# A change to a kernel

A Trainium2 kernel in Tile. Each change is traced through the code before it is run; then its result is given, and at the end why.

## The inputs

From the reference program:

~~~python
D_MODEL = 1024
BATCH = 1
SEQ = 256
DEPTH = 2
D_FF = 2816
EPS = 1e-6
Q_BLOCK = 128
NEG_INF = -1e30
MLA_HEADS = 8
MLA_NOPE_DIM = 64
MLA_ROPE_DIM = 32
MLA_V_DIM = 64
MLA_Q_RANK = 256
MLA_KV_RANK = 128
ROPE_BASE = 10000.0
DIFF_HEADS = 8
DIFF_HEAD_DIM = 32
POOL_WINDOWS = (2, 4, 8, 16)
POOL_GROUP = 128
POOL_WIDTH = POOL_GROUP * len(POOL_WINDOWS)
N_BRANCH = 3
BRANCH_WIDTH = 512
DIFF_QK = DIFF_HEADS * 2 * DIFF_HEAD_DIM
DIFF_V = DIFF_HEADS * 2 * DIFF_HEAD_DIM
GATE_WIDTH = N_BRANCH * D_MODEL
IN_SPLITS = (MLA_Q_RANK, MLA_KV_RANK, MLA_ROPE_DIM, DIFF_QK, DIFF_QK, DIFF_V, POOL_WIDTH, GATE_WIDTH)
IN_WIDTH = sum(IN_SPLITS)
kernel_name = "hybrid_mla_diffattn_pool_macaron"
~~~

The reference program's inputs, by name, type and shape:

~~~text
x: float32 [1, 256, 1024]
positions: int32 [1, 256]
ffn1_norm: float32 [2, 1024]
ffn1_w_gate: float32 [2, 1024, 2816]
ffn1_w_up: float32 [2, 1024, 2816]
ffn1_w_down: float32 [2, 2816, 1024]
mix_norm: float32 [2, 1024]
w_in: float32 [2, 1024, 5536]
mla_q_norm: float32 [2, 256]
mla_w_uq: float32 [2, 256, 768]
mla_kv_norm: float32 [2, 128]
mla_w_ukv: float32 [2, 128, 1024]
diff_lambda_q1: float32 [2, 32]
diff_lambda_k1: float32 [2, 32]
diff_lambda_q2: float32 [2, 32]
diff_lambda_k2: float32 [2, 32]
diff_subln: float32 [2, 64]
pool_w: float32 [2, 4, 128, 128]
pool_b: float32 [2, 4, 128]
pool_scale: float32 [2, 512]
w_branch: float32 [2, 3, 512, 1024]
w_out: float32 [2, 1024, 1024]
ffn2_norm: float32 [2, 1024]
ffn2_w_gate: float32 [2, 1024, 2816]
ffn2_w_up: float32 [2, 1024, 2816]
ffn2_w_down: float32 [2, 2816, 1024]
final_norm: float32 [1024]
~~~

## The kernel

This version passes the check below.

~~~python
import math
from contextlib import ExitStack
import numpy as np
import concourse.bass as bass
import concourse.tile as tile
from concourse import mybir
from concourse.masks import make_identity
from concourse._compat import with_exitstack
F32 = mybir.dt.float32
F32R = mybir.dt.float32r
I32 = mybir.dt.int32
AF = mybir.ActivationFunctionType
ALU = mybir.AluOpType
AX = mybir.AxisListType
P = 128
D = 1024
S = 256
DEPTH = 2
DFF = 2816
EPS = 1e-6
KD = D // P
KF = DFF // P
NH = 8
ROPE_HALF = 16
MLA_SCALE = 96.0 ** -0.5
DIFF_SCALE = 32.0 ** -0.5
NEG = -1e30
C_CQ, C_DQ, C_DK, C_DV, C_P, C_G = 0, 416, 928, 1440, 1952, 2464
SM_F1, SM_MX, SM_F2, SM_QN, SM_KVN, SM_SUB, SM_PB, SM_PS, SM_N = 0, 8, 16, 24, 26, 27, 28, 32, 36
SM_INV = SM_N * DEPTH
SM_RC = SM_INV + ROPE_HALF
SM_DS = SM_RC + 64
SM_SL = SM_DS + 4
SM_W = SM_SL + NH
def ffn_chunks():
    c = 0
    while c < DFF:
        n = min(512, DFF - c)
        yield c, n
        c += n
def plan():
    tiles = []
    def add(name, layer, k, nk, c, nc_):
        tiles.append((name, layer, k, nk, c, nc_))
    def ffn(layer, pre):
        for c, n in ffn_chunks():
            step = 4 if n == 512 else 8
            for w in ("gate", "up"):
                for k in range(0, KD, step):
                    add(f"{pre}_w_{w}", layer, k, step, c, n)
        for half in range(2):
            for k in range(0, KF, 4):
                add(f"{pre}_w_down", layer, k, min(4, KF - k), half * 512, 512)
    for l in range(DEPTH):
        ffn(l, "ffn1")
        for c, n in ((C_CQ, 416), (C_P, 512), (C_DQ, 512)):
            for k in (0, 4):
                add("w_in", l, k, 4, c, n)
        add("mla_w_uq", l, 0, 2, 0, 768)
        add("ukv", l, 0, 1, 0, 1024)
        for c in (C_DK, C_DV):
            for k in (0, 4):
                add("w_in", l, k, 4, c, 512)
        add("pool", l, 0, 4, 0, 128)
        for half in range(2):
            for i in range(3):
                for k in (0, 4):
                    add("w_in", l, k, 4, C_G + i * D + half * 512, 512)
        for half in range(2):
            for i in (2, 0, 1):
                add(f"w_branch{i}", l, 0, 4, half * 512, 512)
        for half in range(2):
            for k in (0, 4):
                add("w_out", l, k, 4, half * 512, 512)
        ffn(l, "ffn2")
    return tiles
@with_exitstack
def trunk(ctx, tc, x, positions, wall, small, lamrow, fnorm, out):
    nc = tc.nc
    offs, off = {}, 0
    for t in plan():
        offs[t] = off
        off += P * t[3] * t[5]
    const = ctx.enter_context(tc.tile_pool(name="const", bufs=1))
    wp = ctx.enter_context(tc.tile_pool(name="wp", bufs=3))
    s8 = ctx.enter_context(tc.tile_pool(name="s8", bufs=1))
    tp = ctx.enter_context(tc.tile_pool(name="tp", bufs=2))
    sp = ctx.enter_context(tc.tile_pool(name="sp", bufs=4))
    pa = ctx.enter_context(tc.tile_pool(name="pa", bufs=4, space=bass.MemoryType.PSUM))
    pt = ctx.enter_context(tc.tile_pool(name="pt", bufs=3, space=bass.MemoryType.PSUM))
    po = ctx.enter_context(tc.tile_pool(name="po", bufs=1, space=bass.MemoryType.PSUM))
    def acc():
        return pa.tile([P, 512], F32, tag="acc", name="acc")
    def trp():
        return pt.tile([P, 512], F32, tag="tr", name="tr")
    def big(shape, dt, name):
        return s8.tile(shape, dt, tag="s8", name=name, bufs=7)
    def big2(shape, dt, name):
        return s8.tile(shape, dt, tag="y", name=name, bufs=3)
    h = const.tile([P, 2, D], F32, name="h")
    ident = const.tile([P, P], F32, name="ident")
    sm = const.tile([P, SM_W], F32, name="sm")
    mhalf = const.tile([P, 16], F32, name="mhalf")
    def load_x(n):
        for t in range(2):
            nc.sync.dma_start(out=h[:, t, n * 512:(n + 1) * 512], in_=x[t * P:(t + 1) * P, n * 512:(n + 1) * 512])
    load_x(0)
    nc.scalar.dma_start(out=sm, in_=small)
    make_identity(nc, ident)
    nc.vector.memset(mhalf, -0.5)
    def col(l, at, n=1):
        return sm[:, l * SM_N + at:l * SM_N + at + n]
    def wsrc(spec):
        _, _, _, nk, _, n = spec
        return wall[offs[spec]:offs[spec] + P * nk * n].rearrange("(p k n) -> p k n", p=P, k=nk)
    def wraw(spec):
        raw = wp.tile([P, spec[3], spec[5]], F32, tag="raw", name="raw")
        nc.sync.dma_start(out=raw, in_=wsrc(spec))
        return raw
    def wsplit(spec):
        _, _, _, nk, _, n = spec
        raw = wp.tile([P, nk, n], F32, tag="raw", name="raw")
        hi = wp.tile([P, nk, n], F32R, tag="hi", name="hi")
        lo = wp.tile([P, nk, n], F32R, tag="lo", name="lo")
        first = offs[spec] < 2 * P * 2048
        step = 1 if first else nk
        for k in range(0, nk, step):
            ks = slice(k, k + step)
            nc.sync.dma_start(out=raw[:, ks], in_=wsrc(spec)[:, ks])
            if offs[spec] == 0 and k == 1:
                load_x(1)
        fl = lambda a: a.rearrange("p k n -> p (k n)")
        rawf, hif, lof = fl(raw), fl(hi), fl(lo)
        step = n if first else nk * n // 2
        for k in range(0, nk * n, step):
            ks = slice(k, k + step)
            nc.scalar.copy(out=hif[:, ks], in_=rawf[:, ks])
            nc.vector.tensor_tensor(out=lof[:, ks], in0=rawf[:, ks], in1=hif[:, ks].bitcast(F32), op=ALU.subtract)
        return hi, lo
    def mm3(ps, lh, ll, rh, rl, start, stop):
        nc.tensor.matmul(ps, lhsT=lh, rhs=rh, start=start, stop=False)
        nc.tensor.matmul(ps, lhsT=lh, rhs=rl, start=False, stop=False)
        nc.tensor.matmul(ps, lhsT=ll, rhs=rh, start=False, stop=stop)
    def gemm_tokens(specs, xh, xl, n, before=None):
        ps = [acc(), acc()]
        last = specs[-1][2] + specs[-1][3] - 1
        for i, spec in enumerate(specs):
            wh, wl = wsplit(spec)
            if before and i == len(specs) - 1:
                before()
            order = [(j, t) for j in range(spec[3]) for t in range(2)]
            if i == len(specs) - 1:
                order.sort(key=lambda jt: jt[1])
            for j, t in order:
                k = spec[2] + j
                if True:
                    tk = slice(t * P, (t + 1) * P)
                    mm3(ps[t][:, :n], xh(k)[:, tk], xl(k)[:, tk], wh[:, j, :], wl[:, j, :], k == 0, k == last)
        return ps
    def rsqrt_mean(dst, src, n):
        nc.vector.tensor_scalar(out=dst, in0=src, scalar1=1.0 / n, scalar2=EPS, op0=ALU.mult, op1=ALU.add)
        nc.gpsimd.tensor_tensor(out=dst, in0=dst, in1=mhalf[:, :dst.shape[1]], op=ALU.pow)
    class Norm:
        def __init__(self, l, at):
            self.l, self.at, self.second = l, at, False
            self.hi = big([P, KD, S], F32R, "uhi")
            self.lo = big([P, KD, S], F32R, "ulo")
            self.ss = sp.tile([P, 2, 2], F32, tag="ss", name="ss", bufs=2)
        def half(self, n, squares=True):
            for j in range(2):
                ps = trp()
                for i in range(2):
                    k = n * 4 + j * 2 + i
                    for t in range(2):
                        nc.tensor.transpose(
                            out=ps[:, (i * 2 + t) * P:(i * 2 + t + 1) * P],
                            in_=h[:, t, k * P:(k + 1) * P], identity=ident)
                for i in range(2):
                    k = n * 4 + j * 2 + i
                    g = col(self.l, self.at + k)
                    src = ps[:, i * S:(i + 1) * S]
                    nc.scalar.activation(out=self.hi[:, k, :], in_=src, func=AF.Identity, scale=g)
                    nc.vector.scalar_tensor_tensor(
                        out=self.lo[:, k, :], in0=src, scalar=g, in1=self.hi[:, k, :].bitcast(F32),
                        op0=ALU.mult, op1=ALU.subtract)
            if squares:
                self.squares(n)
        def squares(self, n):
            if self.second:
                for t in range(2):
                    sq = tp.tile([P, 512], F32, tag="C", name="sq")
                    hs = h[:, t, n * 512:(n + 1) * 512]
                    nc.gpsimd.tensor_tensor(out=sq, in0=hs, in1=hs, op=ALU.mult)
                    nc.vector.tensor_reduce(out=self.ss[:, n, t:t + 1], in_=sq, axis=AX.X, op=ALU.add)
                return
            for t in range(2):
                sq = tp.tile([P, 512], F32, tag="C", name="sq")
                nc.scalar.activation(out=sq, in_=h[:, t, n * 512:(n + 1) * 512], func=AF.Square,
                                     accum_out=self.ss[:, n, t:t + 1])
        def factor(self):
            self.r = sp.tile([P, 2], F32, tag="r", name="r", bufs=2)
            nc.vector.tensor_tensor(out=self.r, in0=self.ss[:, 0, :], in1=self.ss[:, 1, :], op=ALU.add)
            rsqrt_mean(self.r, self.r, D)
        def xh(self, k):
            return self.hi[:, k, :]
        def xl(self, k):
            return self.lo[:, k, :]
    def split_evac(hi, lo, src, scale=None):
        if scale is None:
            nc.scalar.copy(out=hi, in_=src)
            nc.vector.tensor_tensor(out=lo, in0=src, in1=hi.bitcast(F32), op=ALU.subtract)
        else:
            nc.scalar.activation(out=hi, in_=src, func=AF.Identity, scale=scale)
            nc.vector.scalar_tensor_tensor(out=lo, in0=src, scalar=scale, in1=hi.bitcast(F32),
                                           op0=ALU.mult, op1=ALU.subtract)
    def ffn(l, pre, u, following, midway=None):
        ghi = [big([P, 8, S], F32R, "ghi") for _ in range(3)]
        glo = [big2([P, 8, S], F32R, "glo") for _ in range(3)]
        for c, n in ffn_chunks():
            if c == 1024 and midway:
                midway(u.r)
            step = 4 if n == 512 else 8
            ks = range(0, KD, step)
            pg = gemm_tokens([(f"{pre}_w_gate", l, k, step, c, n) for k in ks], u.xh, u.xl, n,
                             (lambda: u.half(1, False)) if u.second else None)
            if c == 0:
                if u.second:
                    u.squares(0)
                    u.squares(1)
                    u.second = False
                u.factor()
            sg = [tp.tile([P, 512], F32, tag="B", name="sg") for _ in range(2)]
            for t in range(2):
                nc.scalar.activation(out=sg[t][:, :n], in_=pg[t][:, :n], func=AF.Silu, scale=u.r[:, t:t + 1])
            pu = gemm_tokens([(f"{pre}_w_up", l, k, step, c, n) for k in ks], u.xh, u.xl, n)
            g = [tp.tile([P, 512], F32, tag="A", name="g", bufs=4) for _ in range(2)]
            for t in range(2):
                nc.vector.scalar_tensor_tensor(out=g[t][:, :n], in0=pu[t][:, :n], scalar=u.r[:, t:t + 1],
                                               in1=sg[t][:, :n], op0=ALU.mult, op1=ALU.mult)
            for j in range(0, n // P, 2):
                ps = trp()
                for i in range(2):
                    for t in range(2):
                        nc.tensor.transpose(out=ps[:, (i * 2 + t) * P:(i * 2 + t + 1) * P],
                                            in_=g[t][:, (j + i) * P:(j + i + 1) * P], identity=ident)
                k = c // P + j
                split_evac(ghi[k // 8][:, k % 8:k % 8 + 2, :].rearrange("p k s -> p (k s)"),
                           glo[k // 8][:, k % 8:k % 8 + 2, :].rearrange("p k s -> p (k s)"), ps)
        nxt = following() if following else None
        for half in range(2):
            pd = gemm_tokens([(f"{pre}_w_down", l, k, min(4, KF - k), half * 512, 512) for k in range(0, KF, 4)],
                             lambda k: ghi[k // 8][:, k % 8, :], lambda k: glo[k // 8][:, k % 8, :], 512)
            for t in range(2):
                hs = h[:, t, half * 512:(half + 1) * 512]
                nc.vector.scalar_tensor_tensor(out=hs, in0=pd[t], scalar=0.5, in1=hs, op0=ALU.mult, op1=ALU.add)
            if nxt:
                nxt.half(half)
            elif l == DEPTH - 1 and pre == "ffn2":
                last_half(half)
        return nxt
    cosk = const.tile([P, 2, ROPE_HALF], F32, name="cosk")
    sink = const.tile([P, 2, ROPE_HALF], F32, name="sink")
    cosq = const.tile([P, 2, ROPE_HALF], F32, name="cosq")
    sinq = const.tile([P, 2, ROPE_HALF], F32, name="sinq")
    mask = const.tile([P, S], F32, name="mask")
    ndist = const.tile([P, 2, S], F32, name="ndist")
    neglam = const.tile([P, DEPTH], F32, name="neglam")
    subc = const.tile([P, DEPTH], F32, name="subc")
    groups = [(0, range(p, NH, 2), P) for p in range(2)]
    groups += [(1, range(p + 4 * j, p + 4 * j + 4, 2), S) for j in range(2) for p in range(2)]
    def tables(after):
        pi = sp.tile([P, 2], I32, tag="pi", name="pi", bufs=1)
        pr = tp.tile([P, S], I32, tag="C", name="pr")
        nc.gpsimd.tensor_copy(out=pi, in_=after)
        nc.gpsimd.tensor_copy(out=pr[:, :2], in_=after)
        nc.scalar.dma_start(out=pi, in_=positions.rearrange("b (t p) -> (b p) t", p=P))
        nc.scalar.dma_start(out=pr, in_=positions.broadcast_to([P, S]))
        part = big([P, 2, 2, S], F32, "part")
        ci = sp.tile([P, 2, 2], I32, tag="ci", name="ci", bufs=1)
        cf = sp.tile([P, 2, 2], F32, tag="cf", name="cf", bufs=1)
        ri = tp.tile([P, 2, S], I32, tag="C", name="ri")
        rf = tp.tile([P, 2, S], F32, tag="B", name="rf")
        for src, di, df in ((pi, ci, cf), (pr, ri, rf)):
            nc.vector.tensor_scalar(out=di[:, 0, :], in0=src, scalar1=12, scalar2=None, op0=ALU.arith_shift_right)
            nc.vector.tensor_scalar(out=di[:, 1, :], in0=src, scalar1=4095, scalar2=None, op0=ALU.bitwise_and)
            nc.vector.tensor_copy(out=df, in_=di)
        for t in range(2):
            nc.vector.tensor_scalar(out=part[:, t, 0, :], in0=rf[:, 0, :], scalar1=cf[:, 0, t:t + 1], scalar2=4096.0,
                                    op0=ALU.subtract, op1=ALU.mult)
            nc.vector.tensor_scalar(out=part[:, t, 1, :], in0=rf[:, 1, :], scalar1=cf[:, 1, t:t + 1], scalar2=None,
                                    op0=ALU.subtract)
            nc.vector.tensor_tensor(out=part[:, t, 0, :], in0=part[:, t, 0, :], in1=part[:, t, 1, :], op=ALU.add)
            nc.vector.scalar_tensor_tensor(out=ndist[:, t, :], in0=part[:, t, 0, :], scalar=-1.0, in1=part[:, t, 0, :],
                                           op0=ALU.mult, op1=ALU.min)
            nc.gpsimd.affine_select(out=ndist[:, t, :], in_=ndist[:, t, :], compare_op=ALU.is_ge, fill=-1e33,
                                    base=t * P, pattern=[[-1, S]], channel_multiplier=1)
        nc.gpsimd.memset(mask, 0.0)
        nc.gpsimd.affine_select(out=mask, in_=mask, compare_op=ALU.is_ge, fill=NEG,
                                base=P, pattern=[[-1, S]], channel_multiplier=1)
        pf = sp.tile([P, 2], F32, tag="pf", name="pf", bufs=1)
        nc.vector.tensor_copy(out=pf, in_=pi)
        ang = sp.tile([P, 2, ROPE_HALF], F32, tag="ang", name="ang", bufs=1)
        kk = sp.tile([P, 2, ROPE_HALF], F32, tag="kk", name="kk", bufs=1)
        for t in range(2):
            nc.vector.tensor_scalar(out=ang[:, t, :], in0=sm[:, SM_INV:SM_INV + ROPE_HALF], scalar1=pf[:, t:t + 1],
                                    scalar2=None, op0=ALU.mult)
        nc.vector.tensor_scalar(out=kk, in0=ang, scalar1=1.0 / (2.0 * math.pi), scalar2=12582912.0,
                                op0=ALU.mult, op1=ALU.add)
        nc.vector.tensor_scalar(out=kk, in0=kk, scalar1=-12582912.0, scalar2=None, op0=ALU.add)
        rest = 2.0 * math.pi
        for bits in (5, 13, 21, 40):
            c = math.floor(rest * 2.0 ** bits) / 2.0 ** bits if bits < 40 else rest
            rest -= c
            nc.vector.scalar_tensor_tensor(out=ang, in0=kk, scalar=-c, in1=ang, op0=ALU.mult, op1=ALU.add)
        lim = 3.1415925
        nc.vector.tensor_scalar(out=ang, in0=ang, scalar1=lim, scalar2=-lim, op0=ALU.min, op1=ALU.max)
        nc.scalar.activation(out=sink, in_=ang, func=AF.Sin)
        nc.scalar.activation(out=kk, in_=ang, func=AF.Abs)
        nc.vector.tensor_scalar(out=kk, in0=kk, scalar1=-1.0, scalar2=math.pi / 2, op0=ALU.mult, op1=ALU.add)
        nc.scalar.activation(out=cosk, in_=kk, func=AF.Sin)
        nc.vector.tensor_scalar(out=sinq, in0=sink, scalar1=MLA_SCALE, scalar2=None, op0=ALU.mult)
        nc.vector.tensor_scalar(out=cosq, in0=cosk, scalar1=MLA_SCALE, scalar2=None, op0=ALU.mult)
        lr = tp.tile([P, DEPTH, 4, 32], F32, tag="C", name="lr")
        nc.scalar.dma_start(out=lr.rearrange("p l f d -> p (l f d)"), in_=lamrow.broadcast_to([P, DEPTH * P]))
        lpr = tp.tile([P, DEPTH, 2, 32], F32, tag="C", name="lpr")
        nc.vector.tensor_tensor(out=lpr, in0=lr[:, :, 0::2, :], in1=lr[:, :, 1::2, :], op=ALU.mult)
        le = sp.tile([P, DEPTH, 2], F32, tag="le", name="le", bufs=1)
        nc.vector.tensor_reduce(out=le, in_=lpr, axis=AX.X, op=ALU.add)
        nc.scalar.activation(out=le, in_=le, func=AF.Exp)
        for l in range(DEPTH):
            li = 0.8 - 0.6 * math.exp(-0.3 * l)
            nc.vector.tensor_tensor(out=neglam[:, l:l + 1], in0=le[:, l, 1:2], in1=le[:, l, 0:1], op=ALU.subtract)
            nc.vector.tensor_scalar(out=neglam[:, l:l + 1], in0=neglam[:, l:l + 1], scalar1=-li, scalar2=None, op0=ALU.add)
            nc.vector.tensor_scalar(out=subc[:, l:l + 1], in0=col(l, SM_SUB), scalar1=1.0 - li, scalar2=None, op0=ALU.mult)
    def rope(eng, dst1, dst2, x1, x2, cos, sin, shape, out_shape=None):
        tmp = [sp.tile(shape, F32, tag="rt", name="rt", bufs=4) for _ in range(4)]
        eng.tensor_tensor(out=tmp[0], in0=x1, in1=cos, op=ALU.mult)
        eng.tensor_tensor(out=tmp[1], in0=x2, in1=sin, op=ALU.mult)
        eng.tensor_tensor(out=tmp[2], in0=x2, in1=cos, op=ALU.mult)
        eng.tensor_tensor(out=tmp[3], in0=x1, in1=sin, op=ALU.mult)
        b = [t.broadcast_to(out_shape) if out_shape else t for t in tmp]
        eng.tensor_tensor(out=dst1, in0=b[0], in1=b[1], op=ALU.subtract)
        eng.tensor_tensor(out=dst2, in0=b[2], in1=b[3], op=ALU.add)
    def mixing(l, u, following):
        wi = lambda c, n: [("w_in", l, k, 4, c, n) for k in (0, 4)]
        ps = gemm_tokens(wi(C_CQ, 416), u.xh, u.xl, 416)
        u.factor()
        dg = tp.tile([P, 2, P], F32, tag="C", name="dg")
        for t in range(2):
            nc.vector.tensor_scalar(out=dg[:, t, :], in0=ident, scalar1=u.r[:, t:t + 1], scalar2=None, op0=ALU.mult)
        prb = trp()
        nc.tensor.matmul(prb[:, :S], lhsT=ones, rhs=dg.rearrange("p t q -> p (t q)"), start=True, stop=True)
        rb = tp.tile([P, S], F32, tag="rb", name="rb", bufs=1)
        nc.vector.tensor_copy(out=rb, in_=prb[:, :S])
        sq2 = sp.tile([P, 2, 2], F32, tag="sq2", name="sq2", bufs=2)
        r2 = sp.tile([P, 2], F32, tag="r2", name="r2", bufs=2)
        nc.vector.tensor_tensor(out=r2, in0=u.r, in1=u.r, op=ALU.mult)
        for t in range(2):
            for i, (a, b) in enumerate(((0, 256), (256, 384))):
                sq = tp.tile([P, 512], F32, tag="C", name="sq")
                nc.scalar.activation(out=sq[:, :b - a], in_=ps[t][:, a:b], func=AF.Square,
                                     accum_out=sq2[:, t, i:i + 1])
            nc.vector.tensor_scalar(out=sq2[:, t, :], in0=sq2[:, t, :], scalar1=r2[:, t:t + 1], scalar2=None, op0=ALU.mult)
        nc.vector.tensor_scalar(out=sq2[:, :, 0], in0=sq2[:, :, 0], scalar1=1.0 / 256, scalar2=EPS, op0=ALU.mult, op1=ALU.add)
        nc.vector.tensor_scalar(out=sq2[:, :, 1], in0=sq2[:, :, 1], scalar1=1.0 / 128, scalar2=EPS, op0=ALU.mult, op1=ALU.add)
        sq2f = sq2.rearrange("p t i -> p (t i)")
        nc.gpsimd.tensor_tensor(out=sq2f, in0=sq2f, in1=mhalf[:, :4], op=ALU.pow)
        cs = []
        for t in range(2):
            nc.vector.tensor_scalar(out=sq2[:, t, :], in0=sq2[:, t, :], scalar1=u.r[:, t:t + 1], scalar2=None, op0=ALU.mult)
            c = tp.tile([P, 512], F32, tag="B", name="c")
            nc.vector.tensor_scalar(out=c[:, :256], in0=ps[t][:, :256], scalar1=sq2[:, t, 0:1], scalar2=None, op0=ALU.mult)
            nc.vector.tensor_scalar(out=c[:, 256:384], in0=ps[t][:, 256:384], scalar1=sq2[:, t, 1:2], scalar2=None, op0=ALU.mult)
            kr = sp.tile([P, 32], F32, tag="kr", name="kr", bufs=2)
            nc.vector.tensor_scalar(out=kr, in0=ps[t][:, 384:416], scalar1=u.r[:, t:t + 1], scalar2=None, op0=ALU.mult)
            krr = c[:, 384:512].rearrange("p (r d) -> p r d", r=4)
            rope(nc.gpsimd, krr[:, :, :16], krr[:, :, 16:], kr[:, :16], kr[:, 16:], cosk[:, t, :], sink[:, t, :], [P, 1, 16], [P, 4, 16])
            cs.append(c)
        cTh = tp.tile([P, 3, S], F32R, tag="cTh", name="cTh", bufs=1)
        cTl = tp.tile([P, 3, S], F32R, tag="cTl", name="cTl", bufs=1)
        q8 = big([P, 8, S], F32, "q8")
        k8 = big([P, 8, S], F32, "k8")
        qT, kT = q8[:96], k8[:96]
        d8 = big([P, 2, 4, S], F32, "d8")
        v8 = big([P, 2, 2, 512], F32, "v8")
        pp = big([P, 2, 4, S], F32, "pp")
        dqT, dkT = d8[:, 0], d8[:, 1]
        pT = pp[:, 0]
        def gemm_dims(c, evac):
            w = [wsplit(spec) for spec in wi(c, 512)]
            for j in range(2):
                ps = acc()
                for i in range(2):
                    m = j * 2 + i
                    for k in range(KD):
                        wh, wl = w[k // 4]
                        mm3(ps[:, i * S:(i + 1) * S], wh[:, k % 4, m * P:(m + 1) * P], wl[:, k % 4, m * P:(m + 1) * P],
                            u.xh(k), u.xl(k), k == 0, k == KD - 1)
                evac(j, ps.rearrange("p (i s) -> p i s", i=2))
        rbb = rb.rearrange("p (o s) -> p o s", o=1).broadcast_to([P, 2, S])
        def scaled(dst, const_):
            def evac(j, ps):
                for i in range(2):
                    nc.vector.scalar_tensor_tensor(out=dst[:, j * 2 + i, :], in0=ps[:, i, :], scalar=const_(j * 2 + i), in1=rb,
                                                   op0=ALU.mult, op1=ALU.mult)
            return evac
        yT = {}
        gemm_dims(C_P, scaled(pT, lambda j: 1.0))
        for j in range(2):
            ptr = trp()
            for i in range(2):
                for t in range(2):
                    nc.tensor.transpose(out=ptr[:, (i * 2 + t) * P:(i * 2 + t + 1) * P],
                                        in_=cs[t][:, (j * 2 + i) * P:(j * 2 + i + 1) * P], identity=ident)
            for i in range(2):
                src = ptr[:, i * S:(i + 1) * S]
                if j * 2 + i < 3:
                    split_evac(cTh[:, j * 2 + i, :], cTl[:, j * 2 + i, :], src, col(l, SM_QN + j * 2 + i))
                else:
                    for e, copy in enumerate((nc.scalar.copy, nc.vector.tensor_copy)):
                        copy(out=k8[64:96, 4 * e:4 * e + 4, :],
                             in_=src[64:96].rearrange("p (o s) -> p o s", o=1).broadcast_to([32, 4, S]))
        gemm_dims(C_DQ, scaled(dqT, lambda j: sm[:, SM_DS + j:SM_DS + j + 1]))
        qns = []
        uqh, uql = wsplit(("mla_w_uq", l, 0, 2, 0, 768))
        for t in range(2):
            cb = cosq[:, t:t + 1, :].broadcast_to([P, 4, 16])
            sb = sinq[:, t:t + 1, :].broadcast_to([P, 4, 16])
            for j in range(2):
                ps = acc()
                for k in range(2):
                    tk, cs_ = slice(t * P, (t + 1) * P), slice(j * 384, (j + 1) * 384)
                    mm3(ps[:, :384], cTh[:, k, tk], cTl[:, k, tk], uqh[:, k, cs_], uql[:, k, cs_], k == 0, k == 1)
                psv = ps[:, :384].rearrange("p (h d) -> p h d", d=96)
                qn = tp.tile([P, 4, 96], F32, tag="qn", name="qn", bufs=4)
                qns.append((t, j, qn))
                qr = sp.tile([P, 4, 32], F32, tag="qr", name="qr", bufs=2)
                nc.scalar.mul(out=qn[:, :, :64], in_=psv[:, :, :64], mul=MLA_SCALE)
                nc.vector.tensor_copy(out=qr, in_=psv[:, :, 64:])
                rope(nc.vector, qn[:, :, 64:80], qn[:, :, 80:], qr[:, :, :16], qr[:, :, 16:], cb, sb, [P, 4, 16])
        kvh, kvl = wsplit(("ukv", l, 0, 1, 0, 1024))
        for j in range(4):
            ps = acc()
            for i in range(2):
                m = j * 2 + i
                cs_ = slice(m * 64, (m + 1) * 64)
                mm3(ps[:64, i * S:(i + 1) * S], kvh[:, 0, cs_], kvl[:, 0, cs_], cTh[:, 2, :], cTl[:, 2, :], True, True)
            nc.vector.tensor_copy(out=kT[:64, 2 * j:2 * j + 2, :].rearrange("p i s -> p (i s)"), in_=ps[:64])
        for t in range(2):
            ps = acc()
            tk = slice(t * P, (t + 1) * P)
            mm3(ps, cTh[:, 2, tk], cTl[:, 2, tk], kvh[:, 0, 512:], kvl[:, 0, 512:], True, True)
            nc.scalar.copy(out=v8[:, 0, t, :], in_=ps)
        for t, j, qn in qns:
            ptr = trp()
            for i in range(4):
                nc.tensor.transpose(out=ptr[:96, i * P:(i + 1) * P], in_=qn[:, i, :], identity=ident)
            nc.vector.tensor_copy(out=qT[:, 4 * j:4 * j + 4, t * P:(t + 1) * P],
                                  in_=ptr[:96].rearrange("p (i q) -> p i q", i=4))
        def scores_mla(g):
            qt, hds, nk = groups[g]
            ps = trp()
            for i, hd in enumerate(hds):
                nc.tensor.matmul(ps[:, i * nk:(i + 1) * nk], lhsT=qT[:, hd, qt * P:(qt + 1) * P], rhs=kT[:, hd, :nk],
                                 start=True, stop=True)
            return ps
        def scores_diff(g, m):
            qt, hds, nk = groups[g]
            ps = trp()
            for i, hd in enumerate(hds):
                a = ((hd % 2) * 2 + m) * 32
                nc.tensor.matmul(ps[:, i * nk:(i + 1) * nk], lhsT=dqT[a:a + 32, hd // 2, qt * P:(qt + 1) * P],
                                 rhs=dkT[a:a + 32, hd // 2, :nk], start=True, stop=True)
            return ps
        def softmax(g, ps, bias, sums, slope):
            qt, hds, nk = groups[g]
            nh = len(hds)
            e = tp.tile([P, 512], F32, tag="A", name="e", bufs=4)
            mx = sp.tile([P, 4], F32, tag="mx", name="mx")
            for i in range(nh):
                sl = slice(i * nk, (i + 1) * nk)
                nc.vector.tensor_tensor_reduce(out=e[:, sl], in0=ps[:, sl], in1=bias, scale=-1.0, scalar=3e38,
                                               op0=ALU.add, op1=ALU.min, accum_out=mx[:, i:i + 1])
            if slope:
                nc.vector.tensor_tensor(out=mx[:, :nh], in0=mx[:, :nh], in1=sm[:, SM_SL + hds[0]:SM_SL + hds[-1] + 1:2],
                                        op=ALU.mult)
            for i, hd in enumerate(hds):
                sl = slice(i * nk, (i + 1) * nk)
                nc.scalar.activation(out=e[:, sl], in_=e[:, sl], func=AF.Exp, bias=mx[:, i:i + 1],
                                     scale=-(2.0 ** -(hd + 1)) if slope else -1.0, accum_out=sums[:, i:i + 1])
            return e
        def attend(g, e, v, o):
            qt, hds, nk = groups[g]
            ptr = trp()
            for j in range(4):
                nc.tensor.transpose(out=ptr[:, j * P:(j + 1) * P], in_=e[:, j * P:(j + 1) * P], identity=ident)
            eT = tp.tile([P, 512], F32, tag="C", name="eT")
            nc.vector.tensor_copy(out=eT, in_=ptr)
            nkt = nk // P
            for i, hd in enumerate(hds):
                for kt in range(nkt):
                    j = i * nkt + kt
                    nc.tensor.matmul(o[:, hd * 64:(hd + 1) * 64], lhsT=eT[:, j * P:(j + 1) * P],
                                     rhs=v[:, kt, hd * 64:(hd + 1) * 64], start=(kt == 0), stop=(kt == nkt - 1))
        def heads(ap):
            return ap.rearrange("p (h d) -> p h d", h=NH)
        def over64(ap):
            return ap.rearrange("p (h o) -> p h o", o=1).broadcast_to([P, NH, 64])
        def finish(branch, qt, o1, scale):
            y = yT[branch]
            ptr = trp()
            for j in range(4):
                nc.tensor.transpose(out=ptr[:, j * P:(j + 1) * P], in_=o1[:, j * P:(j + 1) * P], identity=ident)
            split_evac(y[:, 0, :, qt * P:(qt + 1) * P], y[:, 1, :, qt * P:(qt + 1) * P],
                       ptr.rearrange("p (j q) -> p j q", j=4), scale)
        def normalised(o, sums):
            rs = sp.tile([P, NH], F32, tag="rs", name="rs")
            nc.vector.reciprocal(out=rs, in_=sums)
            o1 = tp.tile([P, 512], F32, tag="B", name="o1")
            nc.vector.tensor_tensor(out=heads(o1), in0=heads(o), in1=over64(rs), op=ALU.mult)
            return o1
        yT[0] = big2([P, 2, 4, S], F32R, "y0")
        late = []
        for qt in range(2):
            o = po.tile([P, 512], F32, tag="o", name="o")
            sums = sp.tile([P, NH], F32, tag="sum", name="sums")
            for g in range(6):
                if groups[g][0] != qt:
                    continue
                _, hds, nk = groups[g]
                hs = slice(hds[0], hds[-1] + 1, 2)
                e = softmax(g, scores_mla(g), mask[:, S - nk:], sums[:, hs], False)
                attend(g, e, v8[:, 0], o)
            late.append((0, qt, normalised(o, sums), None))
            if qt == 1:
                finish(*late.pop(0))
        gemm_dims(C_DK, scaled(dkT, lambda j: 1.0))
        ps = gemm_tokens(wi(C_DV, 512), u.xh, u.xl, 512)
        for t in range(2):
            nc.scalar.activation(out=v8[:, 1, t, :], in_=ps[t], func=AF.Identity, scale=u.r[:, t:t + 1])
        finish(*late.pop(0))
        eng = nc.gpsimd
        for g in range(4):
            src = pT[:, g, :]
            for lev in range(g + 1):
                w = 1 << lev
                dst = pp[:, 1, (g % 2) * 2 + lev % 2, :]
                eng.tensor_tensor(out=dst[:, w:], in0=src[:, w:], in1=src[:, :S - w], op=ALU.add)
                eng.tensor_copy(out=dst[:, :w], in_=src[:, :w])
                src = dst
            w = 2 << g
            rc = sm[:, SM_RC + g * 16:SM_RC + (g + 1) * 16]
            eng.tensor_tensor(out=src[:, :16], in0=src[:, :16], in1=rc, op=ALU.mult)
            eng.tensor_tensor(out=pT[:, g, :16], in0=src[:, :16], in1=pT[:, g, :16], op=ALU.subtract)
            nc.vector.scalar_tensor_tensor(out=pT[:, g, 16:], in0=src[:, 16:], scalar=1.0 / w, in1=pT[:, g, 16:],
                                           op0=ALU.mult, op1=ALU.subtract)
        pw = wraw(("pool", l, 0, 4, 0, 128))
        yT[2] = big2([P, 2, 4, S], F32R, "y2")
        for j in range(2):
            ps = acc()
            for i in range(2):
                g = 2 * j + i
                nc.tensor.matmul(ps[:, i * S:(i + 1) * S], lhsT=pw[:, g, :], rhs=pT[:, g, :], start=True, stop=True)
            y = tp.tile([P, 2, S], F32, tag="C", name="yp")
            for i in range(2):
                g = 2 * j + i
                nc.vector.tensor_scalar(out=y[:, i, :], in0=ps[:, i * S:(i + 1) * S], scalar1=col(l, SM_PB + g),
                                        scalar2=col(l, SM_PS + g), op0=ALU.add, op1=ALU.mult)
            split_evac(yT[2][:, 0, 2 * j:2 * j + 2, :], yT[2][:, 1, 2 * j:2 * j + 2, :], y)
        yT[1] = big2([P, 2, 4, S], F32R, "y1")
        for qt in range(2):
            o = po.tile([P, 512], F32, tag="o", name="o")
            s0 = sp.tile([P, NH], F32, tag="sum", name="s0")
            s1 = sp.tile([P, NH], F32, tag="sum1", name="s1", bufs=2)
            for g in range(6):
                if groups[g][0] != qt:
                    continue
                _, hds, nk = groups[g]
                nh, sl2 = len(hds), slice(hds[0], hds[-1] + 1, 2)
                bs = ndist[:, qt, :nk]
                e0 = softmax(g, scores_diff(g, 0), bs, s0[:, sl2], True)
                e1 = softmax(g, scores_diff(g, 1), bs, s1[:, sl2], True)
                cf = sp.tile([P, 4], F32, tag="cfd", name="cfd")
                nc.vector.reciprocal(out=cf[:, :nh], in_=s1[:, sl2])
                nc.vector.scalar_tensor_tensor(out=cf[:, :nh], in0=s0[:, sl2], scalar=neglam[:, l:l + 1],
                                               in1=cf[:, :nh], op0=ALU.mult, op1=ALU.mult)
                for i in range(nh):
                    sl = slice(i * nk, (i + 1) * nk)
                    nc.vector.scalar_tensor_tensor(out=e0[:, sl], in0=e1[:, sl], scalar=cf[:, i:i + 1], in1=e0[:, sl],
                                                   op0=ALU.mult, op1=ALU.add)
                attend(g, e0, v8[:, 1], o)
            o1 = normalised(o, s0)
            sq = tp.tile([P, 512], F32, tag="C", name="sq")
            nc.gpsimd.tensor_tensor(out=sq, in0=o1, in1=o1, op=ALU.mult)
            hs = sp.tile([P, NH], F32, tag="hs", name="hs")
            nc.vector.tensor_reduce(out=hs, in_=heads(sq), axis=AX.X, op=ALU.add)
            rsqrt_mean(hs, hs, 64)
            nc.gpsimd.tensor_tensor(out=heads(o1), in0=heads(o1), in1=over64(hs), op=ALU.mult)
            late.append((1, qt, o1, subc[:, l:l + 1]))
            if qt == 1:
                finish(*late.pop(0))
        rh = sp.tile([P, 2], F32, tag="rh", name="rh", bufs=2)
        nc.vector.tensor_scalar(out=rh, in0=u.r, scalar1=0.5, scalar2=None, op0=ALU.mult)
        gate = [big([P, 2, D], F32, "gate") for _ in range(3)]
        for half in range(2):
            for i in range(3):
                ps = gemm_tokens(wi(C_G + i * D + half * 512, 512), u.xh, u.xl, 512)
                for t in range(2):
                    nc.scalar.activation(out=gate[i][:, t, half * 512:(half + 1) * 512], in_=ps[t], func=AF.Tanh,
                                         scale=rh[:, t:t + 1])
        def merged(half):
            for j in range(2):
                ptr = trp()
                for i in range(2):
                    for t in range(2):
                        nc.tensor.transpose(out=ptr[:, (i * 2 + t) * P:(i * 2 + t + 1) * P],
                                            in_=m[:, half, t, (2 * j + i) * P:(2 * j + i + 1) * P], identity=ident)
                split_evac(mT[half][:, 0, 2 * j:2 * j + 2, :].rearrange("p k s -> p (k s)"),
                           mT[half][:, 1, 2 * j:2 * j + 2, :].rearrange("p k s -> p (k s)"), ptr, 0.5)
        m = big([P, 2, 2, 512], F32, "m")
        mT = big([P, 2, 4, S], F32R, "mT0"), big([P, 2, 4, S], F32R, "mT1")
        for half in range(2):
            for n, i in enumerate((2, 0, 1)):
                while n == 2 and late:
                    finish(*late.pop(0))
                ps = gemm_tokens([(f"w_branch{i}", l, 0, 4, half * 512, 512)],
                                 lambda k: yT[i][:, 0, k, :], lambda k: yT[i][:, 1, k, :], 512)
                if half and n == 0:
                    merged(0)
                for t in range(2):
                    mh = m[:, half, t, :]
                    gt = gate[i][:, t, half * 512:(half + 1) * 512]
                    if n == 0:
                        nc.vector.scalar_tensor_tensor(out=mh, in0=gt, scalar=1.0, in1=ps[t], op0=ALU.add, op1=ALU.mult)
                    else:
                        tmp = tp.tile([P, 512], F32, tag="C", name="tmp")
                        nc.vector.scalar_tensor_tensor(out=tmp, in0=gt, scalar=1.0, in1=ps[t], op0=ALU.add, op1=ALU.mult)
                        nc.vector.tensor_tensor(out=mh, in0=mh, in1=tmp, op=ALU.add)
        nxt = following()
        for half in range(2):
            ps = gemm_tokens([("w_out", l, k, 4, half * 512, 512) for k in (0, 4)],
                             lambda k: mT[k // 4][:, 0, k % 4, :], lambda k: mT[k // 4][:, 1, k % 4, :], 512,
                             (lambda: merged(1)) if half == 0 else None)
            for t in range(2):
                hs = h[:, t, half * 512:(half + 1) * 512]
                nc.vector.tensor_tensor(out=hs, in0=ps[t], in1=hs, op=ALU.add)
            nxt.half(half)
        return nxt
    ones = const.tile([P, P], F32, name="ones")
    nc.vector.memset(ones, 1.0)
    hf = {}
    def last_half(n):
        if n == 0:
            hf["fn"] = big([P, D], F32, "fn")
            nc.scalar.dma_start(out=hf["fn"], in_=fnorm.broadcast_to([P, D]))
            hf["ss"] = sp.tile([P, 2, 2], F32, tag="ss", name="ss", bufs=2)
            hf["o"] = big([P, 2, D], F32, "of")
            hf["r"] = sp.tile([P, 2], F32, tag="r", name="r", bufs=2)
        ss, o = hf["ss"], hf["o"]
        ns = slice(n * 512, (n + 1) * 512)
        for t in range(2):
            sq = tp.tile([P, 512], F32, tag="C", name="sq")
            nc.scalar.activation(out=sq, in_=h[:, t, ns], func=AF.Square, accum_out=ss[:, n, t:t + 1])
        r = hf["r"]
        if n == 0:
            nc.vector.tensor_scalar(out=r, in0=ss[:, 0, :], scalar1=1.0 / D, scalar2=EPS, op0=ALU.mult, op1=ALU.add)
        else:
            nc.vector.scalar_tensor_tensor(out=r, in0=ss[:, 1, :], scalar=1.0 / D, in1=r, op0=ALU.mult, op1=ALU.add)
            nc.gpsimd.tensor_tensor(out=r, in0=r, in1=mhalf[:, :2], op=ALU.pow)
        for t in range(2):
            nc.vector.tensor_tensor(out=o[:, t, ns], in0=h[:, t, ns], in1=hf["fn"][:, ns], op=ALU.mult)
        if n == 1:
            for t in range(2):
                rt = r[:, t:t + 1]
                nc.vector.tensor_scalar(out=o[:, t, :512], in0=o[:, t, :512], scalar1=rt, scalar2=None, op0=ALU.mult)
                nc.scalar.activation(out=o[:, t, 512:], in_=o[:, t, 512:], func=AF.Identity, scale=rt)
                (nc.sync, nc.scalar)[t].dma_start(out=out[t * P:(t + 1) * P, :], in_=o[:, t, :])
    u = Norm(0, SM_F1)
    u.half(0, False)
    u.second = True
    for l in range(DEPTH):
        u = ffn(l, "ffn1", u, lambda: Norm(l, SM_MX), tables if l == 0 else None)
        u = mixing(l, u, lambda: Norm(l, SM_F2))
        u = ffn(l, "ffn2", u, (lambda: Norm(l + 1, SM_F1)) if l + 1 < DEPTH else None)
def packed_weights(inputs):
    arrays = {k: inputs[k] for k in ("ffn1_w_gate", "ffn1_w_up", "ffn1_w_down", "w_in", "mla_w_uq", "w_out",
                                     "ffn2_w_gate", "ffn2_w_up", "ffn2_w_down")}
    ukv = inputs["mla_w_ukv"].reshape(DEPTH, P, NH, 2, 64)
    arrays["ukv"] = ukv.transpose(0, 1, 3, 2, 4).reshape(DEPTH, P, 1024)
    arrays["pool"] = inputs["pool_w"].reshape(DEPTH, 4 * P, P)
    for i in range(3):
        arrays[f"w_branch{i}"] = inputs["w_branch"][:, i]
    parts = []
    for name, l, k, nk, c, n in plan():
        block = arrays[name][l, k * P:(k + nk) * P, c:c + n]
        parts.append(block.reshape(nk, P, n).transpose(1, 0, 2).reshape(-1))
    return np.concatenate(parts)
def packed_small(inputs):
    small = np.zeros((P, SM_W), np.float32)
    for l in range(DEPTH):
        b = l * SM_N
        for at, name in ((SM_F1, "ffn1_norm"), (SM_MX, "mix_norm"), (SM_F2, "ffn2_norm"), (SM_QN, "mla_q_norm"),
                         (SM_KVN, "mla_kv_norm"), (SM_PB, "pool_b"), (SM_PS, "pool_scale")):
            v = inputs[name][l].reshape(-1, P)
            small[:, b + at:b + at + v.shape[0]] = v.T
        small[:64, b + SM_SUB] = inputs["diff_subln"][l]
        small[64:, b + SM_SUB] = inputs["diff_subln"][l]
    small[:, SM_INV:SM_INV + ROPE_HALF] = np.float32(10000.0) ** (-np.arange(ROPE_HALF, dtype=np.float32) / ROPE_HALF)
    for j in range(4):
        small[:64, SM_DS + j] = np.float32(DIFF_SCALE) * np.float32(2.0) ** (2 * j + 1)
        small[64:, SM_DS + j] = np.float32(DIFF_SCALE) * np.float32(2.0) ** (2 * j + 2)
    small[:, SM_SL:SM_SL + NH] = np.float32(2.0) ** -np.arange(1, NH + 1)
    for g in range(4):
        small[:, SM_RC + g * 16:SM_RC + (g + 1) * 16] = np.float32(1) / np.minimum(np.arange(16) + 1, 2 << g).astype(np.float32)
    return small
def kernel(**inputs):
    import concourse.bacc as bacc
    from concourse.bass_utils import run_bass_kernel_spmd
    inputs = {k: np.asarray(v) for k, v in inputs.items()}
    arrays = {
        "x": np.ascontiguousarray(inputs["x"].reshape(S, D)),
        "positions": np.ascontiguousarray(inputs["positions"].reshape(1, S)),
        "wall": packed_weights(inputs),
        "small": packed_small(inputs),
        "lamrow": np.concatenate([inputs[f"diff_lambda_{n}"][l] for l in range(DEPTH) for n in ("q1", "k1", "q2", "k2")]).reshape(1, -1),
        "fnorm": np.ascontiguousarray(inputs["final_norm"].reshape(1, D)),
    }
    nc = bacc.Bacc("TRN2", target_bir_lowering=False, num_devices=1)
    aps = [nc.dram_tensor(k, a.shape, mybir.dt.from_np(a.dtype), kind="ExternalInput").ap() for k, a in arrays.items()]
    out = nc.dram_tensor("out", (S, D), F32, kind="ExternalOutput").ap()
    with tile.TileContext(nc) as tc:
        trunk(tc, *aps, out)
    r = run_bass_kernel_spmd(nc, [arrays], core_ids=[0])
    return r.results[0]["out"].reshape(1, S, D)
~~~

## The check

Each version is built for the chip and then run in the instruction-level simulator with its race detector on. The run must end, and the outputs must be finite and agree with the reference within bounds. A version can fail by a data race, a semaphore race, a deadlock, NaN or inf, wrong values, a read of memory that it has not written, or a refusal by the build. The simulator fills memory that was never written with NaN and refuses most reads of bytes that still belong to an earlier tile. Tile gives a tile its slot at its first write; tiles of one tag take their slots in the order in which the code first writes them, while other ready work may be reordered; a deadlock over slots is found when the kernel is built.

## Change 1, to the kernel above

~~~diff
--- before.py
+++ after.py
@@ -75,7 +75,7 @@
         ffn(l, "ffn2")
     return tiles
 @with_exitstack
-def trunk(ctx, tc, x, positions, wall, small, lamrow, fnorm, out):
+def trunk(ctx, tc, x, xt, positions, wall, small, lamrow, fnorm, out):
     nc = tc.nc
     offs, off = {}, 0
     for t in plan():
@@ -101,11 +101,11 @@
     ident = const.tile([P, P], F32, name="ident")
     sm = const.tile([P, SM_W], F32, name="sm")
     mhalf = const.tile([P, 16], F32, name="mhalf")
-    def load_x(n):
-        for t in range(2):
-            nc.sync.dma_start(out=h[:, t, n * 512:(n + 1) * 512], in_=x[t * P:(t + 1) * P, n * 512:(n + 1) * 512])
-    load_x(0)
     nc.scalar.dma_start(out=sm, in_=small)
+    xT = s8.tile([P, KD, S], F32, tag="s8", name="xT", bufs=7)
+    def load_xT(k):
+        nc.sync.dma_start(out=xT[:, k:k + 2], in_=xt[k * P:(k + 2) * P].rearrange("(k p) s -> p k s", p=P))
+    load_xT(0)
     make_identity(nc, ident)
     nc.vector.memset(mhalf, -0.5)
     def col(l, at, n=1):
@@ -127,8 +127,8 @@
         for k in range(0, nk, step):
             ks = slice(k, k + step)
             nc.sync.dma_start(out=raw[:, ks], in_=wsrc(spec)[:, ks])
-            if offs[spec] == 0 and k == 1:
-                load_x(1)
+            if offs[spec] == 0 and k < 3:
+                load_xT(2 * k + 2)
         fl = lambda a: a.rearrange("p k n -> p (k n)")
         rawf, hif, lof = fl(raw), fl(hi), fl(lo)
         step = n if first else nk * n // 2
@@ -162,11 +162,11 @@
         nc.gpsimd.tensor_tensor(out=dst, in0=dst, in1=mhalf[:, :dst.shape[1]], op=ALU.pow)
     class Norm:
         def __init__(self, l, at):
-            self.l, self.at, self.second = l, at, False
+            self.l, self.at = l, at
             self.hi = big([P, KD, S], F32R, "uhi")
             self.lo = big([P, KD, S], F32R, "ulo")
             self.ss = sp.tile([P, 2, 2], F32, tag="ss", name="ss", bufs=2)
-        def half(self, n, squares=True):
+        def half(self, n):
             for j in range(2):
                 ps = trp()
                 for i in range(2):
@@ -183,16 +183,14 @@
                     nc.vector.scalar_tensor_tensor(
                         out=self.lo[:, k, :], in0=src, scalar=g, in1=self.hi[:, k, :].bitcast(F32),
                         op0=ALU.mult, op1=ALU.subtract)
-            if squares:
-                self.squares(n)
+            self.squares(n)
+        def first(self):
+            for k in range(KD):
+                g = col(self.l, self.at + k)
+                nc.vector.tensor_scalar(out=self.hi[:, k, :], in0=xT[:, k, :], scalar1=g, scalar2=None, op0=ALU.mult)
+                nc.vector.scalar_tensor_tensor(out=self.lo[:, k, :], in0=xT[:, k, :], scalar=g,
+                                               in1=self.hi[:, k, :].bitcast(F32), op0=ALU.mult, op1=ALU.subtract)
         def squares(self, n):
-            if self.second:
-                for t in range(2):
-                    sq = tp.tile([P, 512], F32, tag="C", name="sq")
-                    hs = h[:, t, n * 512:(n + 1) * 512]
-                    nc.gpsimd.tensor_tensor(out=sq, in0=hs, in1=hs, op=ALU.mult)
-                    nc.vector.tensor_reduce(out=self.ss[:, n, t:t + 1], in_=sq, axis=AX.X, op=ALU.add)
-                return
             for t in range(2):
                 sq = tp.tile([P, 512], F32, tag="C", name="sq")
                 nc.scalar.activation(out=sq, in_=h[:, t, n * 512:(n + 1) * 512], func=AF.Square,
@@ -221,13 +219,14 @@
                 midway(u.r)
             step = 4 if n == 512 else 8
             ks = range(0, KD, step)
-            pg = gemm_tokens([(f"{pre}_w_gate", l, k, step, c, n) for k in ks], u.xh, u.xl, n,
-                             (lambda: u.half(1, False)) if u.second else None)
+            pg = gemm_tokens([(f"{pre}_w_gate", l, k, step, c, n) for k in ks], u.xh, u.xl, n)
             if c == 0:
-                if u.second:
-                    u.squares(0)
-                    u.squares(1)
-                    u.second = False
+                if l == 0 and pre == "ffn1":
+                    for n_ in range(2):
+                        for t in range(2):
+                            cs_ = slice(n_ * 512, (n_ + 1) * 512)
+                            nc.sync.dma_start(out=h[:, t, cs_], in_=x[t * P:(t + 1) * P, cs_])
+                        u.squares(n_)
                 u.factor()
             sg = [tp.tile([P, 512], F32, tag="B", name="sg") for _ in range(2)]
             for t in range(2):
@@ -676,8 +675,7 @@
                 nc.scalar.activation(out=o[:, t, 512:], in_=o[:, t, 512:], func=AF.Identity, scale=rt)
                 (nc.sync, nc.scalar)[t].dma_start(out=out[t * P:(t + 1) * P, :], in_=o[:, t, :])
     u = Norm(0, SM_F1)
-    u.half(0, False)
-    u.second = True
+    u.first()
     for l in range(DEPTH):
         u = ffn(l, "ffn1", u, lambda: Norm(l, SM_MX), tables if l == 0 else None)
         u = mixing(l, u, lambda: Norm(l, SM_F2))
@@ -719,6 +717,7 @@
     inputs = {k: np.asarray(v) for k, v in inputs.items()}
     arrays = {
         "x": np.ascontiguousarray(inputs["x"].reshape(S, D)),
+        "xt": np.ascontiguousarray(inputs["x"].reshape(S, D).T),
         "positions": np.ascontiguousarray(inputs["positions"].reshape(1, S)),
         "wall": packed_weights(inputs),
         "small": packed_small(inputs),
~~~

### Trace

1. The hunks, in order.
- Signature: new DRAM input `xt`, placed after `x`.
- Set-up: `load_x` goes. New tile `xT` [128, 8, 256] fp32, pool `s8`, tag "s8" (7 slots). `load_xT(k)` writes `xT[:, k:k+2]` on the sync queue. `load_xT(0)` is called at once.
- `wsplit`: for the spec with `offs[spec] == 0`, `load_xT(2*k+2)` is called for k < 3, in place of `load_x(1)`.
- `Norm.__init__` and `half`: the `second` flag and `squares` argument go.
- New `Norm.first`: reads `xT[:, k, :]` for k = 0..7, writes `hi` and `lo` (tag "s8", F32R) on VectorE. The GpSimd branch of `squares` goes.
- `ffn`: the `before` hook of the gate GEMM goes. At c == 0 of layer 0 "ffn1", four DMAs fill `h`, and `u.squares(n_)` follows each pair.
- Main: `u.first()` replaces `u.half(0, False)`.
- `kernel`: host array `xt` = x transposed, [1024, 256], inserted second.

2. Do the arguments line up? `arrays` is ordered x, xt, positions, wall, small, lamrow, fnorm. `trunk(tc, *aps, out)` takes `x, xt, positions, wall, small, lamrow, fnorm, out`. The order matches.

3. Is the `load_xT` pattern legal and in range? The source is `xt[k*128:(k+2)*128]`, 256 rows of 256, viewed "(k p) s -> p k s" as [128, 2, 256]. The rearrangement is on the DRAM side. The SBUF side `xT[:, k:k+2]` takes its partitions from dim 0, with 2 KiB contiguous per partition. Both sides are fp32, so no cast is asked of the sync queue. The calls have k = 0, 2, 4, 6, and the last reads rows 768..1023 of 1024. Chunk k of partition p holds feature k*128+p, which matches `col(l, SM_F1 + k)`.

4. Where in program order do the four loads stand?
- `load_xT(0)`: in set-up, writes chunks 0 and 1.
- The other three sit in `wsplit`, under `if offs[spec] == 0 and k < 3`. The spec at offset 0 is the first of `plan()`: ("ffn1_w_gate", 0, 0, 4, 0, 512). There `first` is true, since 0 < 2*128*2048, so step = 1 and k runs 0..3.
- k = 0 gives `load_xT(2)`, chunks 2 and 3. k = 1 gives `load_xT(4)`, chunks 4 and 5. k = 2 gives `load_xT(6)`, chunks 6 and 7. k = 3 gives none.
All eight chunks are covered in the end. The first `wsplit` call, though, comes from `gemm_tokens` inside `ffn(0, "ffn1", ...)`.

5. Where do the reads stand? The main body runs:
`u = Norm(0, SM_F1)`
`u.first()`
`for l in range(DEPTH): u = ffn(l, "ffn1", ...)`
`first()` loops `for k in range(KD)` over all eight chunks before `ffn` is entered. Between `load_xT(0)` and `u.first()` the executed lines are `make_identity`, two memsets, tile declarations and function definitions. None of them calls `wsplit` or `load_xT`.

6. Is each chunk written before `first()` reads it?
- k = 0 and 1: written by `load_xT(0)`, earlier in the program. The VectorE reads depend on that DMA and on the `sm` DMA. These trips are sound.
- k = 2: `tensor_scalar(out=self.hi[:, 2, :], in0=xT[:, 2, :], ...)` reads bytes 2048..3071 of each partition of `xT`. Their only writer, `load_xT(2)`, is traced later.
- k = 5: the writer `load_xT(4)` is also later.
- k = 7: the writer `load_xT(6)` is also later.
Tile derives dependencies from the order in which the code is traced. A read followed by a write is a write-after-read, so `load_xT(2)` is made to wait for the reads of chunks 2 and 3. No schedule can put the load ahead of them. Six chunks, 6 KiB per partition, are read by twelve instructions before anything writes them.

7. How did the earlier code avoid this? `u.half(0, False)` read only `h[:, :, 0:512]`, loaded by `load_x(0)`. The second half was read by the hook `lambda: u.half(1, False)`, which `gemm_tokens` ran at the last spec, after the first `wsplit` had traced `load_x(1)`. The diff removes that hook, and with it the ordering of late load before late read. No line defers k = 2..7 of `first()`.

8. What do the unwritten bytes hold? `xT` is the first tile of tag "s8" to be written, so it takes a fresh slot at `load_xT(0)`. No earlier tile owned those bytes, so this is memory never written. The simulator fills such memory with NaN. If the read at k = 2 is not itself stopped, `hi[:, 2:8]` and `lo[:, 2:8]` become NaN. The matmuls at k = 2 in `mm3` then carry it into both `acc` banks, then to `sg`, `g`, `h` and `out`. The first event in that chain is the read at k = 2, and the NaN follows from it.

9. Does a cycle arise from the write-after-read waits? On the sync queue the order traced is `load_xT(0)`, raw k=0, `load_xT(2)`, raw k=1, and so on. `load_xT(2)` waits on VectorE's `first()` reads. Those need only `load_xT(0)`, `sm`, and slots for `hi` and `lo`. None of them needs a later sync DMA, so the waits resolve.

10. Do the seven "s8" slots suffice? `xT`, `uhi` and `ulo` take three. `xT` is released after its last access, `load_xT(6)`. `ghi[0]` is first written at the end of chunk c = 0, and `part` at c = 1024. Even with `xT` counted, the total is xT, uhi, ulo, ghi ×3, part = 7. The next norm's two tiles come after the chunk loop, when xT, part, uhi and ulo have no further use. `xT` is 8×256×4 = 8192 bytes, equal to the existing slot size, so the space does not grow.

11. Are the operands of `first()` legal? VectorE writes an F32R tile in SBUF from fp32 SBUF with a [128, 1] fp32 pointer scalar, and all operands start at partition 0. F32R is a 4-byte type at aligned offsets. The subtraction reads `hi` back through `.bitcast(F32)` straight after the write on the same engine, a read-after-write on a tracked tile. On rounding to float32r in a VectorE `tensor_scalar` the Trainium skill does not say. The point is left open and carries little weight.

12. Is `h` written before use? The four DMAs fill [t, 512 columns] for both halves, and each `squares(n_)` follows its pair. `u.factor()` follows both. `first()` does not read `h`. The next access is the residual add after the down GEMM. `ss[:, n, t]` gets all four entries through `accum_out`. Later `Norm.half(half)` calls keep their default behaviour, since `second` was false for them.

13. Weighing. Arguments, shapes, slots, queue waits and the new `h` path close. One fault is certain on every schedule: `u.first()` reads `xT[:, 2:8]` before `load_xT(2)`, `load_xT(4)` and `load_xT(6)` are traced, and the dependencies hold those loads behind the reads. The version should fail at the k = 2 read of never-written SBUF. A report of NaN is the second possibility, should the read go through with the fill value.

Verdict before the run: it reads memory that it has not written, or goes out of bounds (chance of passing: 2 in 100).

### Result

The version read memory that it had not written, or went out of bounds.

~~~text
RuntimeError: Attempt to read data for sbuf tensor xT_84 (id: 10) accessed memory that's uninitialized
~~~

## Trying a fix

Step 6 found it: the message's uninitialized tensor `xT_84` is `xT`, whose chunks 2 to 7 `u.first()` reads too early. Each pair's reads must be traced after its load and before its matmuls. Calling `first` pairwise in `wsplit` does so and keeps the loads between the weight loads.

~~~diff
--- before.py
+++ after.py
@@ -130,4 +130,5 @@
             if offs[spec] == 0 and k < 3:
                 load_xT(2 * k + 2)
+                u.first(2 * k + 2)
         fl = lambda a: a.rearrange("p k n -> p (k n)")
         rawf, hif, lof = fl(raw), fl(hi), fl(lo)
@@ -185,6 +186,6 @@
                         op0=ALU.mult, op1=ALU.subtract)
             self.squares(n)
-        def first(self):
-            for k in range(KD):
+        def first(self, k0):
+            for k in range(k0, k0 + 2):
                 g = col(self.l, self.at + k)
                 nc.vector.tensor_scalar(out=self.hi[:, k, :], in0=xT[:, k, :], scalar1=g, scalar2=None, op0=ALU.mult)
@@ -676,5 +677,5 @@
                 (nc.sync, nc.scalar)[t].dma_start(out=out[t * P:(t + 1) * P, :], in_=o[:, t, :])
     u = Norm(0, SM_F1)
-    u.first()
+    u.first(0)
     for l in range(DEPTH):
         u = ffn(l, "ffn1", u, lambda: Norm(l, SM_MX), tables if l == 0 else None)
~~~

Calls with 0, 2, 4 and 6 cover all eight chunks, each after its load. The first `wsplit` returns before any matmul is traced, so `hi` and `lo` are complete. `wsplit` sees the `u` of `trunk`, still the first norm there. `xT` is released after `first(6)`, and the seven slots of "s8" still suffice. What remains is a numerical risk: `hi` is now rounded by `tensor_scalar` on VectorE. That risk is small, since VectorE already writes `lo` as F32R. Chance of passing: 93 in 100.

The patched version passed the check.

The pass confirms that tracing each pair's load ahead of its reads removes the uninitialized read, and that slots and waits hold in the simulator; the patched version was not run on a chip. The patch cures the fault and keeps the transposed load and its interleaving with the weight loads. It gives up nothing of the change, though `wsplit` now calls the norm through `u`. Calling all four loads before `u.first()` would also put every load ahead of its reads, but it would give up that interleaving; it was not run.

## Why change 1 failed

The deciding rule comes from the way the code is traced and from the result: a read is ordered only behind writes traced before it, so each slice of a tile needs its own writer ahead of its first reader.

A chip would be harmed too (not run): the code builds six of eight chunks of `hi` and `lo` from leftover SBUF bytes.

The trace in hindsight. Step 6 decided it, with steps 4 and 5, and all three hold. The first result settles the doubt in steps 8 and 13: the read itself is stopped, so NaN is not reported. The pass of the patched version bears out step 10 on the slots. It does not test the write-after-read waits of step 9: in the patched code each load is traced before the reads of its chunks, so those waits are gone. It keeps the VectorE F32R write of step 11, whose values stay within the bounds of the check; that does not show how a chip rounds. The trace named no second fault, and none appeared.

To carry over. When a tile's load is split into pieces and some are deferred into a helper called later, check for each piece that its DMA is traced before the first read of that slice, above all where the change removes a hook that deferred the matching reads.
